# A change to a kernel

A Trainium2 kernel in Tile. Each change is traced through the code before it is run; then its result is given, and at the end why.

## The inputs

From the reference program:

~~~python
D_MODEL = 1024
BATCH = 1
SEQ = 1024
DEPTH = 1
GRID_W = 64
CTX_LEN = 256
H_A = 8
KV_A = 2
G_A = H_A // KV_A
DH_A = 64
WINDOW = 128
BLOCK = 128
BAND = BLOCK + 2 * WINDOW
H_B = 8
NOPE_B = 64
ROPE_B = 32
V_B = 64
Q_RANK = 384
KV_RANK = 256
MLA_SCALE = (NOPE_B + ROPE_B) ** -0.5
W_QA = H_A * DH_A
W_KA = KV_A * DH_A
W_VA = KV_A * DH_A
IN_WIDTHS = (W_QA, W_KA, W_VA, Q_RANK, KV_RANK, ROPE_B)
IN_DIM = sum(IN_WIDTHS)
SPLIT_POINTS = tuple(int(v) for v in np.cumsum(IN_WIDTHS)[:-1])
MIX_DIM = H_A * DH_A + H_B * V_B
N_EXPERTS = 16
CAP_FACTOR = 2
D_FF = 512
ROPE_BASE = 10000.0
EPS = 1e-6
CHUNK = 64
GDN_HEADS = 4
GDN_DK = 128
GDN_DV = 128
GDN_CONV = 4
ATT_HEADS = 8
ATT_DH = 64
ATT_BAND = 9
REL_CLIP = 128
D_FF_2 = 2816
FFN_CONV = 3
KEY_A = GDN_HEADS * GDN_DK
VAL_A = GDN_HEADS * GDN_DV
WIDTH_B = ATT_HEADS * ATT_DH
IN_SIZES = (KEY_A, KEY_A, VAL_A, VAL_A, GDN_HEADS, GDN_HEADS,
            WIDTH_B, WIDTH_B, WIDTH_B, D_MODEL, D_MODEL)
D_IN = sum(IN_SIZES)
def setup_inputs(seed=0):
    out = dict(first_inputs(seed))
    for name, value in second_inputs(seed + 1).items():
        if name != "x":
            out[name + "_2"] = value
    return out
def setup_inputs(seed=0):
    import zlib
    import numpy as np
    out = dict(_drawn_inputs(seed))
    spreads = {}
    factors = {'ctx': 2.696,
     'b_mod': 6.66,
     'norm_attn': 8.0,
     'norm_ffn': 6.896,
     'sink': 8.0,
     'q_norm': 8.0,
     'kv_norm': 8.0,
     'w_q_up': 2.856,
     'norm_mix_w_2': 4.714,
     'gdn_norm_w_2': 7.558,
     'norm_ffn_w_2': 13.36,
     'conv_ffn_b_2': 14.256,
     'norm_final_w_2': 7.48,
     'rel_bias_2': 3.419}
    for name, (base, spread) in spreads.items():
        noise = np.random.default_rng([zlib.crc32(name.encode()), seed]).standard_normal(out[name].shape)
        drawn = base * np.exp(spread * noise) if base else spread * noise
        out[name] = __import__('jax').numpy.asarray(drawn.astype(out[name].dtype))
    for name, factor in factors.items():
        out[name] = (out[name] * factor).astype(out[name].dtype)
    return out
~~~

## The kernel

This version passes the check below. Parts that the changes do not touch are left out, as marked.

~~~python
import numpy as np
from contextlib import ExitStack
import concourse.bass as bass
import concourse.tile as tile
from concourse import mybir
F32 = mybir.dt.float32
F32R = mybir.dt.float32r
I32 = mybir.dt.int32
U32 = mybir.dt.uint32
AF = mybir.ActivationFunctionType
ALU = mybir.AluOpType
AX = mybir.AxisListType
# ... lines 13 to 15 left out
COLS = {}
# ... lines 17 to 25 left out
class Build:
    def __init__(self, tc, nc, I, out, dbg=None, upto=99):
        self.tc, self.nc, self.I, self.out = tc, nc, I, out
# ... lines 29 to 36 left out
        for _ in range(n):
            self.mm(ps, src[:, :128], src[:, :512], True, True)
    def col(self, name, j=0, n=1):
        o, _ = COLS[name]
# ... lines 41 to 64 left out
        for _ in range(3):
# ... lines 66 to 86 left out
    def consts(self, es):
        nc, tc, I = self.nc, self.tc, self.I
# ... lines 89 to 91 left out
        self.sm = es.enter_context(tc.tile_pool(name="small", bufs=2))
        self.pb = es.enter_context(tc.tile_pool(name="psbig", bufs=2, space=PSUM))
        self.ps = es.enter_context(tc.tile_pool(name="psone", bufs=1, space=PSUM))
# ... lines 95 to 101 left out
    def pt(self, i):
        return self.ps.tile([128, 512], F32, name=f"t{i}")
    def pa(self, lo=0, hi=4):
        self.rot += 1
        return self.pt(lo + self.rot % (hi - lo))
    pq = pa
    def mod_slab(self, pool, s, ps, bufs):
        nc, I = self.nc, self.I
        for hf in range(2):
# ... lines 111 to 133 left out
        pt = self.pa()
# ... lines 135 to 141 left out
    def norm1(self, xp):
        nc, tc, I = self.nc, self.tc, self.I
# ... lines 144 to 150 left out
        A = cp.tile([128, 8, 2], F32, name="A_a")
# ... lines 152 to 203 left out
    def pool(self, name, side="left", **kw):
        return self.tc.tile_pool(name=name, bufs=1, side=side, reuse_waits="tile", **kw)
# ... lines 206 to 216 left out
                raw = pool.tile([128, rk, n], F32, name=tag + "raw", bufs=rawbufs)
# ... lines 218 to 226 left out
    def phase_win(self):
        nc, tc, I = self.nc, self.tc, self.I
        exst, xp = self.opool("xst", "right")
# ... lines 230 to 249 left out
        with self.pool("t0") as st:
# ... lines 251 to 256 left out
            def gemm_t0(g):
# ... lines 258 to 273 left out
                if g:
                    kr = s[:, :, 256:288]
                    t1 = self.sm.tile([128, 2, 32], F32, name="kt1", bufs=1)
                    t2 = self.sm.tile([128, 2, 32], F32, name="kt2", bufs=1)
# ... lines 278 to 389 left out
    def fm_rope(self, st, w, c0, fin, table, half, scale=1.0):
        ps = self.big()
        self.gemm_fm(ps, w, c0, self.h)
        self.rope(st, ps, table, half, fin, scale=scale)
    def rope(self, st, ps, table, half, fin, scale=1.0):
        nc = self.nc
        mask = [(i + half if (i % (2 * half)) < half else i - half) for i in range(32)]
        for hf in range(2):
# ... lines 398 to 406 left out
        nc, tc, I = self.nc, self.tc, self.I
# ... lines 408 to 440 left out
        return dict(b=b, k0=k0, nb=nb, P=[], nm=sm.tile([128, 8], F32, name="nm"),
                    sm=sm.tile([128, 8], F32, name="mmx4"))
    def win_scores(self, wa, u, h, qs, ks, kl, identr, mask, ones, sink):
        nc = self.nc
        b, k0, nb, nm, sm = u["b"], u["k0"], u["nb"], u["nm"], u["sm"]
# ... lines 446 to 473 left out
    def win_pv(self, wa, u):
# ... lines 475 to 479 left out
        def turn(i, g):
# ... lines 481 to 504 left out
    def phase_up(self):
        nc, tc, I = self.nc, self.tc, self.I
# ... lines 507 to 511 left out
        with self.pool("up") as up:
            e2, u2 = self.opool("up2")
# ... lines 514 to 516 left out
            for hf in range(2):
                for k in range(3):
                    s = slice(hf * 512, (hf + 1) * 512)
                    self.split(qhi[:, k, s], qlo[:, k, s], self.cqT[:, k, s], lo_eng="pool" if k == 2 else "dve")
            wq = self.wq
            ropeB = u2.tile([128, 2, 1024], F32, name="ropeB")
            rst = u2.tile([128, 4, 512], F32, name="rst")
            nc.gpsimd.dma_start(ropeB, I["ropeB"].rearrange("p (a b) -> p a b", a=2))
            for i, m in enumerate((4, 5, 0, 1, 2, 3)):
                ps = self.big()
                self.gemm_fm(ps, wq, m * 128, (qhi, qlo), half_outer=i < 2)
                if m < 4:
                    nc.scalar.copy(self.qn[:, m], ps)
# ... lines 530 to 532 left out
            for k in range(2):
                raw = u2.tile([128, 1024], F32, name="wuraw", bufs=2)
                nc.sync.dma_start(raw, I["w_kv_up"][k * 128:(k + 1) * 128])
                self.split(*wk[k], raw)
            e2.close()
# ... lines 538 to 541 left out
            for m in range(4):
                ps = self.big()
                self.gemm_fm(ps, wk, m * 128, (khi, klo))
                nc.scalar.copy(self.kn[:, m, 0:1024], ps)
                p2 = self.pa()
                for k in range(2):
                    self.acc3(p2[:, :256], (wk[k][0][:, m * 128:(m + 1) * 128], wk[k][1][:, m * 128:(m + 1) * 128]),
                              (khi[:, k, 1024:1280], klo[:, k, 1024:1280]), k, k == 1)
                nc.vector.tensor_copy(self.kn[:, m, 1024:1280], p2[:, :256])
# ... lines 551 to 553 left out
            for t in range(10):
                if t < 8:
                    next(self.first)
                    next(self.first)
                ps = self.pa(0, 2)
# ... lines 559 to 561 left out
                nc.scalar.copy(self.Vb[:, t], ps)
# ... lines 563 to 570 left out
    def mla_init_k(self, s, w):
# ... lines 572 to 575 left out
        if w:
            nc.vector.tensor_sub(K[s, 1, 1][0:32], self.krT, K[s, 1, 0][0:32].bitcast(F32))
            nc.scalar.copy(K[s, 0, 1][64:96], K[s, 1, 1][0:32].bitcast(F32))
        else:
            nc.scalar.copy(K[s, 1, 0][0:32], self.krT)
            nc.scalar.copy(K[s, 0, 0][64:96], self.krT)
    def mla_init_q(self, s, w):
        self.zero(self.Q[s, 1, w][32:64])
    def mla_prep_k(self, p, w):
        nc, K, Q, M = self.nc, self.K, self.Q, self.M
        for e in range(2):
# ... lines 587 to 590 left out
            else:
                nc.scalar.copy(K[p % 2, e, 0][r], self.kn[r, p])
    def mla_prep_q(self, s, w):
        nc, K, Q, M = self.nc, self.K, self.Q, self.M
        p, hf = s // 2, s % 2
        cs = slice(hf * 512, (hf + 1) * 512)
        for e in range(2):
# ... lines 598 to 605 left out
            else:
                if e and s >= 3:
                    self.zero(q[32:33])
                nc.scalar.copy(q[r], self.qn[r, p, cs])
                (nc.gpsimd if s > 1 else nc.vector).tensor_copy(q[d], self.qrh[rr, h // 4, cs].bitcast(F32))
    def mla_row_max(self, s):
        nc, K, Q, M = self.nc, self.K, self.Q, self.M
        p = s // 2
        pt = self.pt(2 + s % 2)
        for qb in range(4):
            r = self.sm.tile([128, 8], F32, name="mm", bufs=4)
            for e in range(2):
                nr = 128 if e else 96
                for a in range(2):
# ... lines 620 to 628 left out
                    yield
        yield
        for qb in range(4):
            self.tp(pt[:, qb * 128:(qb + 1) * 128], M[qb])
        for e in range(2):
            m = slice(32, 33) if e else slice(96, 97)
            nc.scalar.copy(Q[s % 3, e, 0][m], pt[m])
            nc.vector.tensor_sub(Q[s % 3, e, 1][m], pt[m], Q[s % 3, e, 0][m].bitcast(F32))
        yield
    def mla_early(self):
# ... lines 639 to 655 left out
        self.first = self.mla_row_max(0)
    def phase_mla(self):
        nc, K, Q = self.nc, self.K, self.Q
        self.sc_mla = 96 ** -0.5
        with self.pool("ml") as ml:
# ... lines 661 to 663 left out
            for t, n, nm in ((Q, 512, "Q"), (K, 1280, "K")):
                for s in range(3 if t is Q else 2):
                    for e in range(2):
                        for w in range(2):
                            if (s, e, w) not in t:
                                t[s, e, w] = ml.tile([128, n], F32R, name=f"{nm}{s}{e}{w}")
            for _ in self.first:
                pass
# ... lines 672 to 678 left out
            order = self.tc.manual_schedule(engines={mybir.EngineType.PE})
            order.__enter__()
            for s in range(8):
                u = dict(p=s // 2, hf=s % 2, po=self.pt(2 + s % 2), P={}, acc=[None, None])
                gen = self.mla_row_max(s + 1) if s < 7 else iter(())
                for kt in range(10):
                    if s == 6 and kt == 1:
                        h, l = (self.uo.tile([128, 4, n], F32R, name=nm) for nm, n in (("qn", 1024), ("kn", 1280)))
                        h, l = (v.rearrange("p a b -> p (a b)") for v in (h, l))
                        self.w_o0 = []
                    if s == 6 and kt > 1:
# ... lines 690 to 694 left out
                        self.w_o0.append((h[:, c], l[:, c]))
# ... lines 696 to 699 left out
                    for e in range(2):
                        self.mla_scores(ml, K, Q, u, s, kt, e)
                        next(gen, None)
# ... lines 703 to 714 left out
            order.__exit__(None, None, None)
    def mla_scores(self, ml, K, Q, u, s, kt, e):
        nc = self.nc
        nr = 128 if e else 97
        ps = self.pa(0, 2)
# ... lines 720 to 722 left out
        for a, (k, q) in enumerate(((kh, qh), (kl, qh), (kh, ql))):
# ... lines 724 to 738 left out
    def mla_out(self, u, ones, rc):
# ... lines 740 to 744 left out
        nc.vector.tensor_mul(self.oT[:, 4 + u["p"], u["hf"] * 512:(u["hf"] + 1) * 512], u["po"], rc)
    def load_row(self, dst, src):
        self.nc.gpsimd.dma_start(dst, src.to_broadcast([128, 1024]))
    def phase_wout(self):
        nc, tc, I = self.nc, self.tc, self.I
        self.xacc = self.dp.tile([1024, 1024], F32, name="xacc")
        self.h2d = self.dp.tile([1024, 1024], F32, name="h2d")
        with self.pool("wo") as wo:
            h = [self.uo.tile([128, 2, 1024], F32R, name=nm).rearrange("p a (b c) -> p (a b) c", c=512)
                 for nm in ("qrh", "qrl")]
            l = self.vb.tile([128, 10, 512], F32R, name="Vb")
            W = [self.w_o0, [(h[k // 4][:, k % 4], l[:, k]) for k in range(8)]]
            for k in range(8):
                raw = wo.tile([128, 512], F32, name="woraw", bufs=7)
                nc.sync.dma_start(raw, I["w_out"][1, k * 128:(k + 1) * 128, :])
                self.split(*W[1][k], raw, lo_eng="pool" if k % 3 == 2 else "dve")
            ga, sh, af = [wo.tile([128, 1024], F32, name=f"mb{i}") for i in range(3)]
            for i, t in enumerate((ga, sh, af, self.gf)):
                nc.sync.dma_start(t, self.modd[:, i * 1024:(i + 1) * 1024].to_broadcast([128, 1024]))
            nfb = wo.tile([128, 1024], F32, name="xn", bufs=2)
            nc.sync.dma_start(nfb, I["norm_ffn"].to_broadcast([128, 1024]))
            nc.vector.scalar_tensor_tensor(af, af, 1.0, nfb, op0=ALU.add, op1=ALU.mult)
            wr = wo.tile([128, 8, 16], F32, name="wr")
            nc.sync.dma_start(wr, I["w_router"].rearrange("(a p) n -> p a n", p=128))
            wrs = wo.tile([128, 8, 32], F32R, name="wrs")
# ... lines 770 to 772 left out
            for t in range(8):
                H.append(self.wout_tile(wo, W, t, ga, sh, af))
                if t in (2, 4, 6):
                    self.logits(wo, H[:2], t - 2, wrs)
# ... lines 777 to 779 left out
            for i in range(2):
                self.logits(wo, H[i:i + 1], 6 + i, wrs)
            self.router_softmax(3, 4)
    def wout_tile(self, wo, W, t, ga, sh, af):
        nc, I = self.nc, self.I
        oh = wo.tile([128, 8, 128], F32R, name="oh", bufs=2)
        ol = wo.tile([128, 8, 128], F32R, name="ol", bufs=2)
        self.split(oh, ol, self.oT[:, :, t * 128:(t + 1) * 128], lo_eng="dve" if t else "pool")
        x = wo.tile([128, 1024], F32, name="x", bufs=2)
        (nc.gpsimd if t > 1 else nc.sync).dma_start(x, I["x"][t * 128:(t + 1) * 128, :])
        ss = self.sm.tile([128, 8], F32, name="ssx")[:, :2]
        xn = wo.tile([128, 1024], F32, name="xn", bufs=2)
        h2 = wo.tile([128, 1024], F32, name="h2", bufs=3)
        for n in range(2):
            ps = self.pa(0, 2)
# ... lines 795 to 809 left out
    def logits(self, wo, h2, t, wr):
# ... lines 811 to 813 left out
        nf = 4 // nt
        w = nt * 128
        for f0 in range(0, 8, nf):
            pt = self.big()[:, :512]
            for f in range(nf):
# ... lines 819 to 821 left out
            th = wo.tile([128, 512], F32R, name="th", bufs=2)
            tl = wo.tile([128, 512], F32R, name="tl", bufs=2)
            self.split(th, tl, pt)
            for f in range(nf):
# ... lines 826 to 829 left out
        lg = wo.tile([32, 256], F32, name="lg", bufs=2)[:, :w]
# ... lines 831 to 870 left out
    def phase_router(self):
        nc, tc, I = self.nc, self.tc, self.I
# ... lines 873 to 876 left out
        with self.pool("rt", "right") as rt:
            wk = [rt.tile([48, 512], F32, name=f"wk{i}") for i in range(2)]
            for a0 in range(0, 4, 2):
                pt = self.pa(0, 2)
# ... lines 881 to 894 left out
            pt = self.pa()
# ... lines 896 to 901 left out
            pj = self.pa()
# ... lines 903 to 905 left out
            B = rt.tile([128, 2, 16], F32, name="B")
            nc.vector.tensor_copy(B, pj[:, :32].rearrange("p (a b) -> p a b", a=2))
            sel = rt.tile([128, 16], F32, name="selm")
            nc.vector.tensor_tensor(sel, T[:, 0, :16], B[:, 0], op=ALU.is_ge)
            nc.vector.tensor_max(val, T[:, 0, :16], B[:, 0])
            nc.vector.tensor_sub(T[:, 1, :16], T[:, 1, :16], B[:, 1])
            nc.vector.tensor_mul(T[:, 1, :16], T[:, 1, :16], sel)
            nc.vector.tensor_add(idx, T[:, 1, :16], B[:, 1])
    def phase_moe(self):
        nc, tc, I = self.nc, self.tc, self.I
        with self.pool("mo") as mo:
# ... lines 917 to 938 left out
            def gate_up(e, x, kk, pgu):
                xh, xl = x
                for ps, nm in zip(pgu, ("w_gate", "w_up")):
                    w = first.pop((e, nm, kk), None) or gu_slab(e, nm, kk)
                    for a in range(4):
                        k = kk * 4 + a
# ... lines 945 to 960 left out
            def down(e, z):
                zh, zl = z
                py = self.big()
                for kk in range(2):
                    w = slab(I["w_down"][e, kk * 256:(kk + 1) * 256, :], 2, 1024, False)
                    for a in range(2):
                        k = kk * 2 + a
# ... lines 968 to 978 left out
            def gu_slab(e, nm, kk):
                on_pool = nm == "w_up" if e > 1 else e == 0 or (nm, kk) == ("w_gate", 0)
                return slab(I[nm][e, kk * 512:(kk + 1) * 512, :], 4, 512, on_pool)
            first = {}
            with tc.manual_schedule(engines={mybir.EngineType.Pool, mybir.EngineType.Activation}):
                for kk in range(2):
                    for nm in ("w_gate", "w_up"):
                        first[0, nm, kk] = gu_slab(0, nm, kk)
                first[1, "w_gate", 0] = gu_slab(1, "w_gate", 0)
                XG = {e: gather(e) for e in range(2)}
                X = {0: xprep(0)}
            with tc.manual_schedule(engines={mybir.EngineType.Pool}):
                Z, Y, zs = {}, {}, None
                for e in range(16):
# ... lines 993 to 998 left out
                    if e:
                        zs = zprep(Z[e - 1])
                    gate_up(e, X[e], 1, pgu)
                    Z[e] = act(pgu)
# ... lines 1003 to 1007 left out
                scatter(15, down(15, zprep(Z[15])))
    def norm2_load(self, xp, t):
        x = xp.tile([128, 1024], F32, name="x", bufs=4)
        self.nc.sync.dma_start(x, self.xacc[t * 128:(t + 1) * 128, :])
        return x
    def norm2_tile(self, xp, x, nf, nm, t):
        nc, sm = self.nc, self.sm
        hi, lo = self.h
        xn = xp.tile([128, 1024], F32, name="xn", bufs=3)
        jk = xp.tile([128, 1024], F32, name="jk", bufs=1)
        ss = sm.tile([128, 8], F32, name="ss2")
        (nc.vector if t < 2 else nc.gpsimd).tensor_mul(xn, x, nf)
# ... lines 1020 to 1027 left out
        nc.vector.scalar_tensor_tensor(xn, xn, r[:, 1:2], nm, op0=ALU.mult, op1=ALU.mult)
        s = slice(t * 128, (t + 1) * 128)
        for f in range(0, 8, 4):
            ps = self.pa(2, 4)
# ... lines 1032 to 1034 left out
    def phase2_win(self):
        nc, tc, I = self.nc, self.tc, self.I
# ... lines 1037 to 1048 left out
        with self.pool("w2") as wp:
# ... lines 1050 to 1054 left out
            def post(wp, m, a):
                p3 = []
                for hf in range(2):
                    pt = self.pa()
                    for c in range(4):
                        self.tp(pt[:, c * 128:(c + 1) * 128], a[:, (hf * 4 + c) * 128:(hf * 4 + c + 1) * 128])
                    p3.append(pt.rearrange("p (c f) -> p c f", c=4))
                tk = wp.tile([128, 8, 128], F32, name="tk", bufs=2)
                if m < 8:
                    for hf in range(2):
                        nc.scalar.activation(tk[:, hf * 4:hf * 4 + 4], p3[hf], AF.Square)
# ... lines 1066 to 1070 left out
                    for hf in range(2):
                        c = slice(hf * 4, hf * 4 + 4)
                        nc.vector.tensor_tensor(tk[:, c], p3[hf], rs[:, c, None].to_broadcast([128, 4, 128]), op=ALU.mult)
                else:
                    for hf in range(2):
                        nc.scalar.copy(tk[:, hf * 4:hf * 4 + 4], p3[hf])
                spill(tk, m // 4, m % 4)
            def tok_gemm(sl, w, t):
                ps = self.pa(0, 2)
# ... lines 1080 to 1082 left out
                if sl == 0:
                    nc.scalar.copy(self.bg[:, t], ps[:, 0:8])
# ... lines 1085 to 1097 left out
            with self.pool("xst2", "right") as xp:
                nf = xp.tile([128, 1024], F32, name="nf")
                nm = xp.tile([128, 1024], F32, name="nm")
                nc.sync.dma_start(nf, I["norm_final"].to_broadcast([128, 1024]))
                nc.sync.dma_start(nm, I["norm_mix"].to_broadcast([128, 1024]))
                with tc.high_priority():
                    w = load(I["w2b"][0], 344)
                X = [self.norm2_load(xp, t) for t in range(2)]
                for t in range(9):
                    if t < 2:
                        self.warm(X[t], 3)
                        with tc.high_priority():
                            self.norm2_tile(xp, X[t], nf, nm, t)
                    elif t < 8:
                        self.norm2_tile(xp, self.norm2_load(xp, t), nf, nm, t)
# ... lines 1113 to 1148 left out
            with self.pool("inv") as ip:
                gen = self.gdn_invert(ip)
                for sl in range(1, 3):
                    w = load(I["w2b"][sl], 344)
                    for t in range(8):
                        for _ in range(3):
                            next(gen, None)
                        tok_gemm(sl, w, t)
                for _ in gen:
                    pass
# ... lines 1159 to 1161 left out
        with self.pool("w3", "right") as wp:
            with self.pool("gd2") as gp:
                gdn = self.gdn_all(gp)
                for sl in range(10, 16):
                    for m in self.gate_slab(wp, sl):
                        for _ in range(6):
                            next(gdn, None)
                for _ in gdn:
                    pass
            self.ebpr, bp = self.opool("bpair")
            self.pair = {i: self.band_pair(bp, i) for i in range(2)}
            self.bpair = bp
            for sl in range(16, 18):
                for m in self.gate_slab(wp, sl):
                    pass
    def gate_slab(self, wp, sl):
        nc = self.nc
        w = self.load_w(wp, self.I["w2a"][sl], 256, tag="w", rawbufs=3, bufs=6)
        for mm in range(2):
            yield mm
# ... lines 1182 to 1186 left out
    def gdn_all(self, gp):
        L = {}
        def run(c):
            for x in self.gdn_solve(gp, c):
                L[c] = x
                yield
        yield from run(0)
        tail = None
        for c in range(8):
            nx = run(c + 1) if c < 7 else iter(())
            step = self.gdn_step(gp, c, L[c])
            for i in range(4):
                next(step)
                next(nx, None)
                if i == 1 and tail:
                    next(tail)
                yield
            tail = step
            yield from nx
        next(tail)
    def gdn_prep(self, gp):
        nc, tc, I = self.nc, self.tc, self.I
# ... lines 1209 to 1226 left out
        ps = self.pa()
# ... lines 1228 to 1235 left out
        self.S = None
    def gdn_local(self, gp, c):
        nc, I = self.nc, self.I
# ... lines 1239 to 1241 left out
        for w in range(2):
            pt = self.pa()
            for h in range(4):
                self.tp(pt[:, h * 128:(h + 1) * 128], qk[:, 1 - w, h * 128:(h + 1) * 128])
            nc.scalar.copy(gx[:, w], pt.rearrange("p (h i) -> p h i", h=4))
# ... lines 1247 to 1249 left out
        pd = self.pa()
# ... lines 1251 to 1266 left out
    def gdn_invert(self, gp):
# ... lines 1268 to 1274 left out
        yield
        for j in range(30, -1, -1):
# ... lines 1277 to 1280 left out
            yield
        nc.gpsimd.dma_start(self.rd, R)
        yield
    def gdn_solve(self, gp, c):
# ... lines 1285 to 1295 left out
        yield L
        for l in range(2):
# ... lines 1298 to 1301 left out
            nc.scalar.copy(T, pT)
            yield L
# ... lines 1304 to 1307 left out
            Z = gp.tile([128, 512], F32, name="Z", bufs=1)
            nc.scalar.copy(Z, pz)
            yield L
            pr = self.pg()
            for h in range(4):
                hs = slice(h * 128, (h + 1) * 128)
                self.mm(pr[:, hs], Z[:, hs], R[:, h], True, True)
# ... lines 1315 to 1318 left out
            yield L
    def gdn_step(self, gp, c, L):
        nc, I = self.nc, self.I
        gx, qk, R = L["gx"], L["qk"], L["R"]
        def b3(t):
# ... lines 1324 to 1327 left out
        if c:
            p1 = self.pg()
            for h in range(4):
                self.mm(p1[:, h * 128:(h + 1) * 128], gx[:, 0, h], self.S[:, h], True, True)
            r = gp.tile([128, 4, 128], F32, name="r", bufs=1)
            for h in range(4):
                nc.vector.scalar_tensor_tensor(r[:, h], p1[:, h * 128:(h + 1) * 128], self.ngam[:, c, h:h + 1],
                                               v[:, h], op0=ALU.mult, op1=ALU.add)
            p4 = self.pg()
            for h in range(4):
                self.mm(p4[:, h * 128:(h + 1) * 128], gx[:, 1, h], self.S[:, h], True, True)
            o1 = gp.tile([128, 4, 128], F32, name="o1", bufs=1)
            nc.vector.tensor_tensor(o1, h3(p4), b3(self.gam), op=ALU.mult)
        else:
            r = v
        yield
        p2 = self.pg()
        for h in range(4):
            self.mm(p2[:, h * 128:(h + 1) * 128], R[:, h], r[:, h], True, True)
        u = gp.tile([128, 4, 128], F32, name="u", bufs=1)
        nc.vector.tensor_tensor(u, h3(p2), b3(self.beta), op=ALU.mult)
        yield
        if c < 7:
            kd = gp.tile([128, 4, 128], F32, name="kd", bufs=1)
            nc.gpsimd.tensor_tensor(kd, h3(qk[:, 0]), b3(self.kdf), op=ALU.mult)
            p5 = self.pg()
            for h in range(4):
                self.mm(p5[:, h * 128:(h + 1) * 128], kd[:, h], u[:, h], True, True)
            Sn = gp.tile([128, 4, 128], F32, name="S", bufs=2)
            if c:
                for h in range(4):
                    nc.vector.scalar_tensor_tensor(Sn[:, h], self.S[:, h], self.gl[:, c, h:h + 1],
                                                   p5[:, h * 128:(h + 1) * 128], op0=ALU.mult, op1=ALU.add)
            else:
                nc.vector.tensor_copy(Sn, h3(p5))
            self.S = Sn
# ... lines 1364 to 1371 left out
        yield
# ... lines 1373 to 1379 left out
        yield
        pt = self.pg()
# ... lines 1382 to 1385 left out
        nc.scalar.activation(oT, h3(pt), AF.Copy, scale=self.col("gdn_norm"))
        nc.gpsimd.dma_start(self.oad[:, :, cs].rearrange("h p t -> p h t"), oT)
        yield
    def pg(self):
        return self.pa(2, 4)
    def band_prep(self, bp):
        nc, I = self.nc, self.I
# ... lines 1393 to 1411 left out
    def band_pair(self, bp, m):
# ... lines 1413 to 1419 left out
        for e in range(2):
# ... lines 1421 to 1426 left out
            copy = nc.scalar.copy if m < 2 else nc.gpsimd.tensor_copy
            eng = nc.vector if m < 2 else nc.gpsimd
            copy(ks[:, e], T[1, e])
            copy(qs[:, e], T[0, e])
            eng.tensor_sub(kl[:, e], T[1, e], ks[:, e].bitcast(F32))
            eng.tensor_sub(qs[o, e], T[0, e][o], qs[o, e].bitcast(F32))
        copy(bh, self.tz[:, 2 * m:2 * m + 2])
        eng.tensor_sub(bl, self.tz[:, 2 * m:2 * m + 2], bh.bitcast(F32))
        return qs, ks, kl, bh, bl
    def band_scores(self, bp, m, b, pre):
# ... lines 1437 to 1445 left out
        for e in range(2):
# ... lines 1447 to 1468 left out
            P.append(p)
        return m, b, k0, nk, P
    def band_pv(self, bp, m, b, k0, nk, P):
# ... lines 1472 to 1476 left out
        while i < nk:
            n2 = min(2, nk - i)
            pt = self.pa(0, 2)
            for kk in range(n2):
                for e in range(2):
                    c = kk * 256 + e * 128
                    self.tp(pt[:, c:c + 128], P[e][:, (i + kk) * 128:(i + kk + 1) * 128])
            PT = bp.tile([128, 512], F32, name="bPT", bufs=3)
            nc.scalar.copy(PT[:, :n2 * 256], pt[:, :n2 * 256])
            for kk in range(n2):
                kt = (k0 // 128) + i + kk
                for e in range(2):
                    c = kk * 256 + e * 128
                    h = 2 * m + e
                    self.mm(po[e * 64:(e + 1) * 64], self.vb2[:, kt, h * 64:(h + 1) * 64], PT[:, c:c + 128],
                            i + kk == 0, i + kk == nk - 1)
# ... lines 1493 to 1495 left out
    def phase2_mix(self):
        nc, tc, I = self.nc, self.tc, self.I
# ... lines 1498 to 1500 left out
        with self.pool("gd") as gp:
            pre = self.pair
            pend = None
            for m in range(4):
                for b in range(8):
# ... lines 1506 to 1516 left out
                    if m == 2 and b == 2:
                        self.w_b0 = [self.load_w(br, I[nm][0], 256, ks=4, kb=4, tag="wa", rawbufs=1, bufs=2)
                                     for nm in ("w_ba", "w_bb")]
# ... lines 1520 to 1524 left out
                    if m == 3:
                        next(part, None)
            self.band_pv(gp, *pend)
    def branch_a(self):
        for m in range(2):
            for hf in range(2):
                s = slice(hf * 512, (hf + 1) * 512)
                c = slice(m * 128, (m + 1) * 128)
                ps = self.pt(2)
                for k, w in enumerate(self.w_b0[0]):
                    self.acc3(ps, (w[0][:, c], w[1][:, c]), (self.oa[0][:, k, s], self.oa[1][:, k, s]), k, k == 3)
                self.nc.vector.tensor_mul(self.sg0[m][:, s], ps, self.sg0[m][:, s])
                yield
    def phase2_branch(self):
# ... lines 1539 to 1544 stand in the diff
            for mm in range(2):
                m = sl * 2 + mm
                sg = [self.sg0[m]] if sl == 0 else []
                for a in range(len(sg), 2):
                    t = self.b3.tile([128, 1024], F32, name="sg", bufs=4)
                    nc.sync.dma_start(t, self.sgd[a * 8 + m])
                    sg.append(t)
                for a, act in enumerate((self.oa, self.ob)):
                    if sl == 0 and a == 0:
                        continue
                    ps = self.big()
                    self.gemm_fm(ps, wab[a], mm * 128, act)
                    nc.vector.tensor_mul(sg[a], ps, sg[a])
                nc.vector.tensor_add(sg[0], sg[0], sg[1])
                for hf in range(2):
                    self.split(self.mix[hf][0][:, m], self.mix[hf][1][:, m], sg[0][:, hf * 512:(hf + 1) * 512])
    def prod(self, ps, A, B):
        for k in range(4):
            c = slice(k * 128, (k + 1) * 128)
            self.acc3(ps, [v[:, c] for v in A], [v[:, k] for v in B], k, k == 3)
        return ps
    def phase2_wout(self):
        nc, tc, I = self.nc, self.tc, self.I
        B = self.B = {nm: [self.hp.tile([128, 4, 512], F32R, name=f"B{nm}{w}") for w in "hl"]
                      for nm in ("11", "21", "t1", "t2")}
        xs = [self.xp.tile([128, 1024], F32, name=f"xs{t}") for t in range(8)]
# ... lines 1571 to 1583 stand in the diff
            xn = XN[t]
            nc.scalar.activation(xn, xs[t], AF.Square, accum_out=ss)
            rs = self.rsqrt(ss, 1.0 / 1024)
            nc.vector.scalar_tensor_tensor(xn, xs[t], rs, nm, op0=ALU.mult, op1=ALU.mult)
            nc.gpsimd.dma_start(self.xsd[t * 128:(t + 1) * 128, :], xs[t])
        def put(op, i, src):
            ps = self.pa(2, 4)
            for f in range(4):
                self.tp(ps[:, f * 128:(f + 1) * 128], src[:, f * 128:(f + 1) * 128])
            s = slice(i * 128, (i + 1) * 128)
            self.split(B[op][0][:, :, s], B[op][1][:, :, s], ps.rearrange("p (a b) -> p a b", a=4))
        def post(t):
            normed(t)
            x = XN[t]
            if t < 4:
                put("11", t, x[:, :512])
# ... lines 1600 to 1612 stand in the diff
            A = [wo.tile([128, 512], F32R, name=f"wa{w}", bufs=6) for w in ("hi", "lo")]
            self.split(*A, raw)
# ... lines 1615 to 1623 stand in the diff
                    s = slice(i * 128, (i + 1) * 128)
                    mh, ml = self.mix[hf]
                    for k in range(8):
                        self.acc3(ps[:, :256], (mh[:, k, s], ml[:, k, s]), W[k], k, k == 7)
                    cs = slice(n * 256, (n + 1) * 256)
                    nc.vector.tensor_add(xs[t][:, cs], xs[t][:, cs], ps[:, :256])
                    if n == 3 and hf == 1:
                        post(t)
                if hf == 1 and n < 2:
                    post(2 * n)
                    post(2 * n + 1)
            if hf == 0:
# ... lines 1636 to 1666 stand in the diff
                return raw.rearrange("p (a n) -> p a n", a=4)
            def op(src):
                A = [fp.tile([128, 512], F32R, name=f"A{w}", bufs=8) for w in "hl"]
                self.split(*A, src)
                return A
            fp.tile([128, 1024], F32, name="cacc", bufs=3)
            for w in "hl":
                fp.tile([128, 512], F32R, name=f"A{w}", bufs=8)
            fp.tile([128, 512], F32, name="S", bufs=3)
            def conv(x, m):
                t = fp.tile([128, 1024], F32, name="cacc", bufs=3)
                nc.scalar.activation(t, x, AF.Identity, scale=self.col("conv_f", 88 + m), bias=self.col("conv_fb", m))
                for tap in range(1, 3):
                    nc.vector.scalar_tensor_tensor(t[:, tap:], x[:, :1024 - tap],
# ... lines 1681 to 1687 stand in the diff
                nc.gpsimd.tensor_sub(S[1], S[0], raw[:, 0])
                if j > 1:
                    p1 = self.prod(self.pa(), op(raw[:, 0]), B["11"])
                else:
# ... lines 1692 to 1725 stand in the diff
                self.load_row(nf, I["norm_final2"])
                for bt in range(2):
                    big = [self.big(), self.big()]
                    one = [self.pa() for i in range(4)]
                    banks = [[v[:, :512], v[:, 512:]] for v in big] + [one[:2], one[2:]]
                    for i in range(4):
                        t = bt * 4 + i
# ... lines 1733 to 1746 stand in the diff
                            self.acc3(banks[i][n], [v[:, s] for v in Z[kk]], W[kk][n], kp * 2 + kk, kp * 2 + kk == 21)
                        if kp < 10:
                            for kk in range(2):
                                for i in range(4):
                                    for n in range(2):
                                        part(i, n, kk)
                            continue
                        for i in range(4):
                            t = bt * 4 + i
                            x = xt[t]
                            ss = self.sm.tile([128, 8], F32, name="ssx")
                            y = dn.tile([128, 1024], F32, name="y", bufs=3)
                            for n in range(2):
                                for kk in range(2):
                                    part(i, n, kk)
# ... lines 1762 to 1764 left out
                            self.phase2_final(x, nf, t, y, ss)
    def phase2_final(self, x, nf, t, y, ss):
# ... lines 1767 to 1769 left out
        if t in (4, 6):
            nc.scalar.activation(y, x, AF.Copy, scale=rs)
            nc.gpsimd.tensor_mul(y, y, nf)
            nc.sync.dma_start(self.out[t * 128:(t + 1) * 128, :], y)
        else:
            for n in range(2):
                cs = slice(n * 512, (n + 1) * 512)
                nc.vector.scalar_tensor_tensor(y[:, cs], x[:, cs], rs, nf[:, cs], op0=ALU.mult, op1=ALU.mult)
                nc.sync.dma_start(self.out[t * 128:(t + 1) * 128, cs], y[:, cs])
    def build(self):
        nc, tc, I = self.nc, self.tc, self.I
        pool = self.opool
        with ExitStack() as es:
# ... lines 1783 to 1790 left out
            ewp.close()
            ehp.close()
# ... lines 1793 to 1796 left out
            def mods():
                for s in (1, 2):
                    yield from self.mod_slab(md, s, self.pt(2), 4)
            self.phase_window(mods())
            emd.close()
            self.eq.close()
            self.ev.close()
# ... lines 1804 to 1806 left out
            self.e1.close()
            self.dbg("oT", self.oT)
            self.emk.close()
# ... lines 1810 to 1812 left out
            eu.close()
            evb.close()
            er.close()
# ... lines 1816 to 1818 left out
            em.close()
            ek.close()
# ... lines 1821 to 1823 left out
            eh.close()
            for nm in ("bg", "qkvz"):
                self.dbg(nm, getattr(self, nm))
            er, self.br = pool("br", "right")
            self.phase2_mix()
            self.dbg("oad", self.oad)
            self.ebpr.close()
            self.epre.close()
            eb.close()
            em, self.mp = pool("mp")
            e2, self.b2 = pool("b2")
            e3, self.b3 = pool("b3")
            self.phase2_branch()
            e3.close()
            er.close()
# ... lines 1839 to 1848 stand in the diff
            ef.close()
def prepare(inputs):
    g = {k: np.asarray(v) for k, v in inputs.items()}
    f32 = np.float32
    def colmat(v, n):
        return np.ascontiguousarray(v.reshape(n, 128).T)
    A = {}
    A["x"] = g["x"][0]
    A["ctx"] = g["ctx"][0]
    A["ident"] = np.eye(128, dtype=f32)
    parts = [colmat(g["norm_attn"][0], 8), colmat(g["norm_ffn"][0], 8), colmat(g["q_norm"][0], 3),
# ... lines 1860 to 1873 left out
    def table(nf):
        inv = np.power(f32(10000.0), -np.arange(nf, dtype=f32) / f32(nf)).astype(f32)
# ... lines 1876 to 1897 left out
    wo = g["w_out"][0]
    wo = np.concatenate([wo[:512].reshape(2, 4, 64, 1024).transpose(1, 0, 2, 3).reshape(512, 1024), wo[512:]], 0)
    A["w_out"] = np.stack([wo[:, :512], wo[:, 512:]])
# ... lines 1901 to 1907 left out
    A["norm_ffn2"] = g["norm_ffn_w_2"]
    A["norm_final"] = g["norm_final"][None]
# ... lines 1910 to 1922 left out
    for nm, k in (("w_ba", "w_branch_a_2"), ("w_bb", "w_branch_b_2")):
        A[nm] = g[k][0].reshape(512, 4, 256).transpose(1, 0, 2)
    wo = g["w_out_2"][0]
    A["w_out2"] = wo.reshape(1024, 4, 256).transpose(1, 0, 2)
# ... lines 1927 to 1935 left out
    I = {k: nc.dram_tensor("in_" + k, v.shape, mybir.dt.from_np(v.dtype), kind="ExternalInput").ap()
         for k, v in arrays.items()}
# ... lines 1938 to 1942 left out
~~~

## The check

Each version is built for the chip and then run in the instruction-level simulator with its race detector on. The run must end, and the outputs must be finite and agree with the reference within bounds. A version can fail by a data race, a semaphore race, a deadlock, NaN or inf, wrong values, a read of memory that it has not written, or a refusal by the build. The simulator fills memory that was never written with NaN and refuses most reads of bytes that still belong to an earlier tile. Tile gives a tile its slot at its first write; tiles of one tag take their slots in the order in which the code first writes them, while other ready work may be reordered; a deadlock over slots is found when the kernel is built.

## Change 1, to the kernel above

~~~diff
--- before.py
+++ after.py
@@ -1539,6 +1539,9 @@
         nc, tc, I = self.nc, self.tc, self.I
         self.mix = [[self.mp.tile([128, 8, 512], F32R, name=f"m{w}{hf}") for w in "hl"] for hf in range(2)]
         b2 = self.b2
+        self.rows2 = [b2.tile([128, 1024], F32, name=f"row{i}") for i in range(2)]
+        for t, nm in zip(self.rows2, ("norm_final", "norm_ffn2")):
+            self.load_row(t, I[nm])
         for sl in range(4):
             wab = self.w_b0 if sl == 0 else [
                 self.load_w(b2, I[nm][sl], 256, ks=4, kb=2, tag="wa", rawbufs=2, bufs=6) for nm in ("w_ba", "w_bb")]
@@ -1571,13 +1574,10 @@
         self.xsd = self.dp.tile([1024, 1024], F32, name="xsd")
         for t in range(8):
             nc.sync.dma_start(xs[t], self.xacc[t * 128:(t + 1) * 128, :])
-        wo, b3 = self.b2, self.b3
-        nf = b3.tile([128, 1024], F32, name="row")
-        self.load_row(nf, I["norm_final"])
+        wo = self.b2
+        nf, nm = self.rows2
         for t in range(8):
             nc.vector.scalar_tensor_tensor(xs[t], xs[t], self.r1[:, t:t + 1], nf, op0=ALU.mult, op1=ALU.mult)
-        nm = b3.tile([128, 1024], F32, name="row")
-        self.load_row(nm, I["norm_ffn2"])
         XN = []
         def normed(t):
             ss = self.sm.tile([128, 8], F32, name="ssx")[:, :1]
@@ -1600,13 +1600,11 @@
                 put("21", t, x[:, 512:])
                 return
             y = XN[t - 4]
-            t2 = b3.tile([128, 512], F32, name="t2", bufs=2)
-            nc.vector.tensor_sub(y[:, :512], x[:, :512], y[:, :512])
-            nc.vector.tensor_sub(t2, x[:, 512:], y[:, :512])
-            put("t1", t - 4, y[:, :512])
-            put("t2", t - 4, t2)
-            nc.gpsimd.tensor_sub(x[:, :512], x[:, 512:], x[:, :512])
-            nc.gpsimd.tensor_sub(y[:, 512:], y[:, 512:], t2)
+            t2 = T2[t] = self.xp.tile([128, 1024], F32, name=f"xs{t - 4}")[:, :512]
+            nc.gpsimd.tensor_sub(y[:, :512], x[:, :512], y[:, :512])
+            nc.gpsimd.tensor_sub(t2, x[:, 512:], y[:, :512])
+            nc.vector.tensor_sub(x[:, :512], x[:, 512:], x[:, :512])
+        T2 = {}
         def early(j, b):
             raw = wo.tile([128, 512], F32, name="waraw", bufs=2)
             nc.sync.dma_start(raw, I["w_up2"][j, :, b * 512:(b + 1) * 512])
@@ -1615,9 +1613,13 @@
             return A
         def load(src):
             return self.load_w(wo, src, 256, ks=8, kb=2, tag="wa", rawbufs=2, bufs=6)
+        order = self.order = tc.manual_schedule(engines={mybir.EngineType.PE})
         for hf in range(2):
             for n in range(4):
                 W = load(I["w_out2"][n])
+                if hf and n == 3:
+                    E = {(j, b): early(j, b) for j in range(2) for b in range(2)}
+                    order.__enter__()
                 for i in range(4):
                     t = hf * 4 + i
                     ps = self.pa(0, 2)
@@ -1636,31 +1638,31 @@
                 for w in "hl":
                     v = self.mp.tile([128, 4, 1024], F32, name=f"m{w}0")
                     XN += [v[:, i] for i in range(4)]
-        E = {(j, b): early(j, b) for b in range(2) for j in range(2)}
         ab = [self.big() for _ in range(2)]
-        self.ff0 = [[self.prod(ab[j][:, b * 512:(b + 1) * 512], E[j, b], B[nm]) for b, nm in enumerate(("11", "21"))]
-                    for j in range(2)]
+        self.ff0 = [[], []]
+        for i in range(4):
+            j, b = i // 2, i % 2
+            self.ff0[j].append(self.prod(ab[j][:, b * 512:(b + 1) * 512], E[j, b], B["21" if b else "11"]))
+            put("t1", i, XN[i][:, :512])
+            put("t2", i, T2[4 + i])
+            nc.gpsimd.tensor_sub(XN[i][:, 512:], XN[i][:, 512:], T2[4 + i])
         def late(op, slot, srcs):
             v = self.mp.tile([128, 8, 512], F32R, name=slot)
             B[op] = v[:, :4], v[:, 4:]
             for i, src in enumerate(srcs):
                 put(op, i, src)
-        late("t3", "mh1", [XN[4 + i][:, :512] for i in range(4)])
-        late("t4", "ml1", [XN[i][:, 512:] for i in range(4)])
-        late("22", "mh0", [XN[4 + i][:, 512:] for i in range(4)])
+        self.late = [lambda: late("t3", "mh1", [XN[4 + i][:, :512] for i in range(4)]),
+                     lambda: late("t4", "ml1", [XN[i][:, 512:] for i in range(4)]),
+                     lambda: late("22", "mh0", [XN[4 + i][:, 512:] for i in range(4)])]
     def phase2_ffn(self):
         nc, tc, I = self.nc, self.tc, self.I
         B = self.B
         self.zd = self.dp.tile([22, 128, 1024], F32, name="zd")
         xt = {}
         with self.pool("ff") as fp:
-            work = self.mp.tile([128, 4, 1024], F32, name="ml0")
-            self.turn = 0
-            def gu():
-                self.turn += 1
-                return work[:, self.turn % 2]
+            work = []
             def half(i):
-                return work[:, 2 + i // 2, i % 2 * 512:i % 2 * 512 + 512]
+                return work[0][:, 2 + i // 2, i % 2 * 512:i % 2 * 512 + 512]
             def raw_of(src, a=4):
                 raw = fp.tile([128, 2048], F32, name="raw", bufs=2)
                 nc.sync.dma_start(raw.rearrange("p (a n) -> p a n", a=a), src)
@@ -1681,7 +1683,7 @@
                                                    self.col("conv_f", (2 - tap) * 44 + m), t[:, tap:],
                                                    op0=ALU.mult, op1=ALU.add)
                 return t
-            for j in range(22):
+            def pair(j):
                 raw = raw_of(I["w_up2"][j].rearrange("p (b n) -> p b n", b=4))
                 S = [fp.tile([128, 512], F32, name="S", bufs=3) for _ in range(3)]
                 nc.gpsimd.tensor_add(S[0], raw[:, 2], raw[:, 3])
@@ -1692,34 +1694,51 @@
                     p1, p2 = self.ff0[j]
                 s = self.fa.tile([128, 512], F32, name="s", bufs=2)
                 nc.scalar.copy(s, p1)
-                p6 = self.prod(self.pa(), op(S[1]), B["t2"])
-                u2 = half(0)
-                nc.vector.tensor_add(u2, p6, s)
-                p5 = self.prod(self.pa(), op(S[0]), B["t1"])
-                c5 = half(1)
-                nc.scalar.copy(c5, p5)
+                p6 = self.prod(self.pa() if j else self.pt(0), op(S[1]), B["t2"])
+                yield
+                p5 = self.prod(self.pa() if j else self.pt(1), op(S[0]), B["t1"])
+                yield
                 if j > 1:
                     p2 = self.prod(self.pa(), op(raw[:, 1]), B["21"])
-                g, u = gu(), gu()
-                nc.vector.tensor_add(g[:, :512], p2, s)
                 nc.gpsimd.tensor_sub(S[2], raw[:, 0], raw[:, 2])
-                p7 = self.prod(self.pa(), op(S[2]), B["t3"])
-                u3 = half(2)
-                nc.vector.tensor_add(u3, p7, u2)
+                if j:
+                    evac1(s, p6, p5, p2)
+                p7 = self.prod(self.pa() if j else p1, op(S[2]), B["t3"])
+                yield
+                if not j:
+                    work.append(self.mp.tile([128, 4, 1024], F32, name="ml0"))
+                    evac1(s, p6, p5, p2)
                 S4 = fp.tile([128, 512], F32, name="S", bufs=3)
                 nc.gpsimd.tensor_sub(S4, raw[:, 1], S[1])
+                u3 = half(2)
+                nc.vector.tensor_add(u3, p7, half(0))
                 u4 = half(3)
-                nc.gpsimd.tensor_add(u4, u2, c5)
+                nc.gpsimd.tensor_add(u4, half(0), half(1))
+                g, u = work[0][:, 0], work[0][:, 1]
                 p3 = self.prod(self.pa(), op(S4), B["22"])
                 nc.vector.tensor_add(g[:, 512:], p3, u4)
                 tg = conv(g, j)
                 p4 = self.prod(self.pa(), op(raw[:, 3]), B["t4"])
-                nc.gpsimd.tensor_add(u[:, 512:], u3, c5)
+                nc.gpsimd.tensor_add(u[:, 512:], u3, half(1))
                 nc.vector.tensor_add(u[:, :512], p4, u3)
                 tu = conv(u, j + 22)
                 nc.scalar.activation(tg, tg, AF.Silu)
                 nc.gpsimd.tensor_mul(tg, tg, tu)
                 nc.gpsimd.dma_start(self.zd[j], tg)
+            def evac1(s, p6, p5, p2):
+                nc.vector.tensor_add(half(0), p6, s)
+                nc.scalar.copy(half(1), p5)
+                nc.vector.tensor_add(work[0][:, 0, :512], p2, s)
+            first = pair(0)
+            for late in self.late:
+                next(first)
+                late()
+            for _ in first:
+                pass
+            self.order.__exit__(None, None, None)
+            for j in range(1, 22):
+                for _ in pair(j):
+                    pass
             self.eh.close()
             with self.pool("dn", "right") as dn:
                 nf = dn.tile([128, 1024], F32, name="nf")
@@ -1733,14 +1752,13 @@
                         xt[t] = dn.tile([128, 1024], F32, name="xt", bufs=8)
                         nc.sync.dma_start(xt[t], self.xsd[t * 128:(t + 1) * 128, :])
                     for kp in range(11):
-                        z = gu()
+                        z = [self.fa.tile([128, 512], F32, name="s", bufs=2) for _ in range(2)]
                         for kk in range(2):
-                            nc.sync.dma_start(z[:, kk * 512:(kk + 1) * 512],
-                                              self.zd[kp * 2 + kk, :, bt * 512:(bt + 1) * 512])
+                            nc.sync.dma_start(z[kk], self.zd[kp * 2 + kk, :, bt * 512:(bt + 1) * 512])
                         raw = raw_of(I["w_down2"][kp * 256:(kp + 1) * 256, :].rearrange("(a p) n -> p a n", p=128), 2)
                         Z, W = [], []
                         for kk in range(2):
-                            Z.append(op(z[:, kk * 512:(kk + 1) * 512]))
+                            Z.append(op(z[kk]))
                             W.append([op(raw[:, kk * 2 + n]) for n in range(2)])
                         def part(i, n, kk):
                             s = slice(i * 128, (i + 1) * 128)
@@ -1839,10 +1857,8 @@
             ef, self.fa = pool("fa", "right")
             self.eh, self.hp = pool("hp3", "right")
             ex, self.xp = pool("xp", "right")
-            e3, self.b3 = pool("b4")
             self.phase2_wout()
             ex.close()
-            e3.close()
             e2.close()
             self.phase2_ffn()
             em.close()
~~~

### Trace

1. The diff, in order.
   - phase2_branch: two new 4 KiB/partition tiles `row0`, `row1` in pool `b2`, loaded through `load_row`.
   - phase2_wout top: `b3` rows removed; `nf, nm = self.rows2`.
   - `post`, t≥4: `t2` moves to xp tags `xs0`..`xs3`; the t1/t2 puts leave; subtractions change engine.
   - Loop: PE manual order and `early` loads at hf=1, n=3.
   - After the loop: ff0 products interleaved with the t1/t2 puts; `late` calls become lambdas.
   - phase2_ffn: generator `pair(j)`, `work` created late, p6/p5 on `t0`/`t1` and p7 on p1 for j=0.
   - Down part: z moves to fa tag `s`.
   - build: pool `b4` goes.

2. Are the row bytes written before they are read? `self.load_row(t, I[nm])` writes both whole rows in phase2_branch; `nf` is read in the xs scaling and `nm` in `normed`. The pool closes at `e2.close()`, after phase2_wout. Both sources are the ones used before. Closed by the `load_row` line.

3. The new `t2` for t=4 takes tag `xs0`. The old `xs[0]` is last used by the DMA to `xsd` inside `normed(0)`, reached at hf=1, n=0; `xs[3]` is released after `post(3)` at n=1. The new tiles are written at n=3, so the slots come free without depending on later work. T2 is read by `put("t2", ...)` and a Pool subtraction, all before `ex.close()`.

4. Arithmetic of `post(4)`: y0 = x0 − y0, t2 = x1 − y0, x0 = x1 − x0, and y1 −= t2 after the puts. The values match the removed lines, since t2 does not read y1 and `late` t4 reads y1 afterwards. All operands are SBUF, legal for Pool.

5. Can the E loads jam? Tags for the wa halves have 6 buffers; W for n=3 takes 4, and E adds 4. E0 and E1 wait for n=2 blocks; E2 and E3 wait for the first two n=3 blocks. Those are released by the n=3 matmuls, which stand on PE before the ff0 products and do not read E. Only PE is fixed; DVE may take the PSUM adds while E2 waits. The n=3 posts issue no PE work. No cycle.

6. PSUM at j=0. `ab` holds both big slots, four banks. Puts use `pa(2, 4)`, so `t2`/`t3`. p6 on `t0` and p5 on `t1` stay live over three `late` calls, none of which touches those banks. p7 goes to `p1`, whose reader `nc.scalar.copy(s, p1)` comes earlier and is tracked; p2 is in the other bank of ab[0]. p3 and p4 come after evac1 and the p7 add. Closed by these lines.

7. Does `work` in `ml0` displace live XN? XN[4..7] sits in `ml0`; its last readers are the transposes of `late("22")`, run after the third yield and before `work.append`. The `mh0` slot for "22" needs XN[0..3] done: t1 puts and `late("t4")` come earlier. p7 needs B["t3"], put after yield 1; p3 and p4 follow "22" and "t4". PE order has no back edge here.

8. Middle pair, j=5: p1, p6, p5, p2 take four rotating banks, evac1 empties p6, p5, p2, then p7 reuses p1's bank after the s copy. Tag `S` is first written S0, S1, S2, S4 over three slots; S4 waits for the split of S0. g and u are rows 0 and 1, and halves use rows 2 and 3, so nothing overlaps. In the down part, two z tiles fill the two `s` slots and are freed by `op(z[kk])`; the last kp=10 behaves alike.

9. Space in phase2_wout: mp 64 KiB, b2 28+8, B 8×8=64, xs 8×4=32, `s` 4: 200 KiB plus constants. The removed b4 held 4 (row) + 4 (t2) = 8, so that peak is unchanged.

10. Space in phase2_branch, where b4 never lived and the 8 KiB is pure growth. In bytes per partition:
   - mix: 4 × 8×512×4 = 65536.
   - b2: `wa` hi and lo, 6×2048 each = 24576; raw 2×2048 = 4096; rows 2×4096 = 8192; together 36864.
   - b3: `sg`, 4×4096 = 16384.
   - `oa` and `ob`, hi and lo, [128,4,1024] fp32 as indexed by `branch_a` and `gemm_fm`: 4×16384 = 65536.
   - `sg0`: two [128,1024] tiles, 8192.
   - `w_b0`, `kb=4`, `bufs=2`: hi and lo 2×4096 each = 16384.
   Sum 208896 = 204 KiB. The allocations of oa, ob and sg0 are left out, but their reads in phase2_branch keep them live.

11. Still uncounted in the same window: `w_b0`'s raw buffer in br (`rawbufs=1`), 4 KiB if the block size matches `kb=4` as the b2 raw matches `kb=2`; the column constants (conv_f and its bias alone reach 176 columns, 704 bytes); the identity; and the `small` pool with its doubled tags. That is about 3 KiB beyond the raw. The Trainium skill's SBUF page gives about 208 KiB usable on trn2 after the descriptor scratch. The estimate is 211 KiB; before the change it was about 203, which fits, in line with the passing build.

12. Does anything free space there? `er.close()` for br comes after `self.phase2_branch()`, and `b3` closes after it too; mp and b2 stay. `load_w`'s raw size and the small totals are left out, so the excess is an estimate of a few KiB, not exact.

13. Weighing: data flow, PSUM banks, slot order and PE order close. The riskiest new access otherwise is p7 over p1, closed by the tracked read into `s`. The allocation of `row0`/`row1` in b2 while br and b3 are open is the one place where the sum passes the limit, and it would be met at the build, ahead of everything else. The forecast is a refusal for space, with real doubt because the margin rests on small left-out tiles.

Verdict before the run: the build refuses it (chance of passing: 46 in 100).

### Result

The version passed the check.

## Why change 1 passed

A near version deadlocked:

~~~text
DeadlockException: Deadlock detected!
Tile ml0_18647 (needed by I-18650, InstTensorTensor from kernel.py::1731) is waiting for a slot of tag 'ml0' (without tag= or offset=, a tile's tag is its name) of pool 'mp' (bufs=1); all of that tag's slots are held by ml0_17666.
Tile S_18918 (needed by I-18919, InstTensorTensor from kernel.py::1712) is waiting for a slot of tag 'S' (without tag= or offset=, a tile's tag is its name) of pool 'ff' (bufs=3); all of that tag's slots are held by S_18822, S_18823, S_18824.
[cut]
~~~

From that version to this one:

~~~diff
--- before.py
+++ after.py
@@ -1695,7 +1695,7 @@
                 s = self.fa.tile([128, 512], F32, name="s", bufs=2)
                 nc.scalar.copy(s, p1)
-                p6 = self.prod(self.pa(), op(S[1]), B["t2"])
+                p6 = self.prod(self.pa() if j else self.pt(0), op(S[1]), B["t2"])
                 yield
-                p5 = self.prod(self.pa(), op(S[0]), B["t1"])
+                p5 = self.prod(self.pa() if j else self.pt(1), op(S[0]), B["t1"])
                 yield
                 if j > 1:
@@ -1704,5 +1704,5 @@
                 if j:
                     evac1(s, p6, p5, p2)
-                p7 = self.prod(self.pa(), op(S[2]), B["t3"])
+                p7 = self.prod(self.pa() if j else p1, op(S[2]), B["t3"])
                 yield
                 if not j:
~~~

The riskiest place is `pair(0)`. p6, p5 and p7 are written before the first, second and third `late` call, and each stays unread in PSUM while the `late` calls after it transpose through `self.pa(2, 4)`, which is only `t2` and `t3`. p6 and p5 are emptied by `evac1` into `work[0]`, and p7 by the `u3` add. That tile is a new `ml0`, whose slot is free only after `late("22")` has transposed XN[4..7]. So none of the three may occupy `t2` or `t3`.

The new lines keep this: `self.pt(0)`, `self.pt(1)`, and `p1`, a half of a big tile already copied into `s`.

In the near version all three came from `self.pa()`. Each put advances `rot` once, and four puts separate successive products, so with p6 in bank b, p5 gets b+1 and p7 b+2 (mod 4). Three of the four banks always include `t2` or `t3`, and four successive puts use both, so some `late` must wait for an evacuation that itself waits for it.

The message fits: `ml0_18647` waits for `ml0_17666`, needed by the TensorTensor at line 1731. Counted from the hunk header, that is the add of p2 and `s` in `evac1`, which writes the same new `ml0` tile as the `half(0)` add. The `S_18918` wait, at line 1712, is an `S4` subtraction; the tiles holding its slots are numbered after I-18650, so it belongs to a pair after `pair(0)` and is likely a consequence. The rule comes from the code and the message: a slot is reused only after its last reader. Tile found the cycle while building, so no program reached a chip.

The trace in hindsight. Steps 11 and 13 went wrong. Step 10's printed items add up correctly to 208896 bytes, about 4,000 below the limit of about 208 KiB, so the printed lines show no overflow for `row0` and `row1`. Step 11 went past the limit by adding a raw buffer, "4 KiB if the block size matches", and "about 3 KiB" of small tiles, against a limit the SBUF page gives as approximately 208 KiB. Step 12 called this an estimate, yet step 13 spoke of "the one place where the sum passes the limit". The run refutes that excess; which term was too high, or whether the limit is larger, is not shown.

Steps 6 and 7 closed the real risk, since p6, p5 and p7 avoid `t2` and `t3` and `work` waits for `late("22")`. Step 6 said that p6 and p5 both live over three `late` calls, but p5 is written after the first and lives over two; its bank argument stands. Step 6 also did not count what `pa()` would have given, and step 13 named p7 over `p1` as the riskiest access only for the reader of `p1`. The fault that the trace forecast, lack of space, is absent from the passing version.

To carry over. When products stay in PSUM across yields while other code rotates through some of the same banks, count the rotation and follow whether evacuating each product depends on that other code. A space total that crosses an approximate limit only through guessed terms is not a finding.
